# A change to a kernel

A Trainium2 kernel in Tile. Each change is traced through the code before it is run; then its result is given, and at the end why.

## The inputs

From the reference program:

~~~python
D_MODEL = 1024
BATCH = 1
SEQ = 1024
DEPTH = 1
NSA_HEADS = 8
NSA_KV_HEADS = 2
HEAD_DIM = 64
CMP_BLOCK = 32
CMP_STRIDE = 16
CMP_HIDDEN = 256
SEL_BLOCK = 64
N_SEL = 16
WINDOW = 512
Q_BLOCK = 64
FORCE_BONUS = 1e3
NEG_INF = -1e30
ROPE_THETA = 500000.0
ROPE_DIM = HEAD_DIM // 4
SSM_WIDTH = D_MODEL // 2
SSM_GROUP = 16
SSM_GROUPS = SSM_WIDTH // SSM_GROUP
SSM_STATE = 64
D_FF = 4 * D_MODEL
EPS = 1e-6
NSA_WIDTH = NSA_HEADS * HEAD_DIM
KV_WIDTH = NSA_KV_HEADS * HEAD_DIM
SPLITS = (NSA_WIDTH, 6 * KV_WIDTH, 3 * NSA_HEADS, SSM_WIDTH, 2 * D_MODEL)
IN_WIDTH = sum(SPLITS)
kernel_name = "hybrid_nsa_s5_gated_block"
~~~

The reference program's inputs, by name, type and shape:

~~~text
x: float32 [1, 1024, 1024]
norm_mix_g: float32 [1, 1024]
w_in: float32 [1, 1024, 3864]
cmp_pe: float32 [1, 32, 64]
cmp_k_w1: float32 [1, 2048, 256]
cmp_k_w2: float32 [1, 256, 64]
cmp_v_w1: float32 [1, 2048, 256]
cmp_v_w2: float32 [1, 256, 64]
ssm_lam_re: float32 [1, 32, 64]
ssm_lam_im: float32 [1, 32, 64]
ssm_log_step: float32 [1, 32]
ssm_b_re: float32 [1, 32, 64, 16]
ssm_b_im: float32 [1, 32, 64, 16]
ssm_c_re: float32 [1, 32, 16, 64]
ssm_c_im: float32 [1, 32, 16, 64]
ssm_d: float32 [1, 512]
w_attn_branch: float32 [1, 512, 1024]
w_ssm_val: float32 [1, 512, 1024]
w_ssm_gate: float32 [1, 512, 1024]
w_out: float32 [1, 1024, 1024]
norm_mlp_g: float32 [1, 1024]
w_up: float32 [1, 1024, 4096]
w_down: float32 [1, 4096, 1024]
norm_final_g: float32 [1024]
~~~

## The kernel

This version passes the check below. Parts that the changes do not touch are left out, as marked.

~~~python
import math
from contextlib import ExitStack
import numpy as np
import concourse.bass as bass
import concourse.tile as tile
from concourse import mybir
from concourse.masks import make_identity
from concourse._compat import with_exitstack
F32 = mybir.dt.float32
F32R = mybir.dt.float32r
AF = mybir.ActivationFunctionType
ALU = mybir.AluOpType
AX = mybir.AxisListType
PSUM = bass.MemoryType.PSUM
DRAM = bass.MemoryType.DRAM
P = 128
S = 1024
D = 1024
# ... lines 19 to 30 stand in the diff
INV2PI = 1.0 / (2.0 * math.pi)
MAGIC = 12582912.0
PI2 = (6.28125, 1.9350051879882812e-3, 3.0199159819567529e-7)
PI_LO = 3.1415925
def f32(ap):
    return ap.bitcast(F32)
@with_exitstack
def hybrid_block(ctx: ExitStack, tc: tile.TileContext, a: dict, out: bass.AP, dbg=None):
    nc = tc.nc
    V, A, G, T = nc.vector, nc.scalar, nc.gpsimd, nc.tensor
    cpool = ctx.enter_context(tc.tile_pool(name="cpool", bufs=1))
    dram = ctx.enter_context(tc.tile_pool(name="scratch", bufs=1, space=DRAM))
    oppool = ctx.enter_context(tc.tile_pool(name="oppool", bufs=8))
    ident = cpool.tile([P, P], F32, name="ident")
    make_identity(nc, ident)
    identr = cpool.tile([P, P], F32R, name="identr")
    V.tensor_copy(identr, ident)
    g_mix = cpool.tile([P, KD], F32, name="g_mix")
# ... lines 49 to 60 stand in the diff
        return oppool.tile([P, 2, S], F32R, name=name, tag="opT")
    def weights(pool, src, n, hi=None, lo=None):
        raw = pool.tile([P, n], F32, name="raw", tag="raw", bufs=nbuf[0])
        nc.sync.dma_start(raw, src)
        w = pool.tile([P, 2, n], F32R, name="w", tag="w", bufs=nbuf[1])
        (hi or A.copy)(w[:, 0, :], raw)
        (lo or V.tensor_tensor)(w[:, 1, :], raw, f32(w[:, 0, :]), op=ALU.subtract)
        return w
    def mm3(ps, pairs, first=True, last=True):
        n = len(pairs)
        for i, (wh, wl, xh, xl) in enumerate(pairs):
            T.matmul(ps, lhsT=wh, rhs=xh, start=first and i == 0, stop=False)
            T.matmul(ps, lhsT=wl, rhs=xh, start=False, stop=False)
            T.matmul(ps, lhsT=wh, rhs=xl, start=False, stop=last and i == n - 1)
    def rms_rows(pool, xb, jtag, jb):
        junk = pool.tile([P, D], F32, name="junk", tag=jtag, bufs=jb)
        ss = pool.tile([P, 2], F32, name="ss", tag="ss")
        A.activation(junk, xb, AF.Square, accum_out=ss[:, 0:1])
        V.tensor_scalar(ss[:, 1:2], ss[:, 0:1], 1.0 / D, EPS, op0=ALU.mult, op1=ALU.add)
        rstd = pool.tile([P, 1], F32, name="rstd", tag="rstd")
        G.tensor_tensor(rstd, ss[:, 1:2], neghalf, op=ALU.pow)
        return rstd
    def transpose_norm(pool, ppool, xs4, gain, dst, half):
        for k in range(KD):
            pt = ppool.tile([P, 512], F32, name="pt", tag="d")
            for j in range(4):
                T.transpose(pt[:, j * P:(j + 1) * P], xs4[j][:, k * P:(k + 1) * P], ident)
            sl = slice(half * 512, half * 512 + 512)
            A.activation(dst[k][:, 0, sl], pt, AF.Copy, scale=gain[:, k:k + 1])
            V.scalar_tensor_tensor(dst[k][:, 1, sl], pt, gain[:, k:k + 1], f32(dst[k][:, 0, sl]),
                                   op0=ALU.mult, op1=ALU.subtract)
    def merge_unit(dps, pool, f, tag="mst", bufs=2):
        w = weights(wpool, a["w_mg"][f], S, lo=G.tensor_tensor)
        for h in range(2):
            hs = slice(h * 512, h * 512 + 512)
            ps = dps.tile([P, 512], F32, name="ps_m", tag="d")
            mm3(ps, [(w[:, 0, k * P:(k + 1) * P], w[:, 1, k * P:(k + 1) * P], hT[k][:, 0, hs], hT[k][:, 1, hs])
                     for k in range(KD)])
            st = pool.tile([P, 512], F32, name="mst", tag=tag, bufs=bufs)
            A.activation(st, ps, AF.Tanh, scale=0.5)
            (nc.scalar, nc.sync, nc.gpsimd)[MGQ].dma_start(mg_d[f][:, hs], st)
    kvc = cpool.tile([P, 2, 2, 64], F32R, name="kvc")
    vcc = cpool.tile([64, 2, 2, 64], F32R, name="vcc")
    wpool = ctx.enter_context(tc.tile_pool(name="wpool", bufs=1))
# ... lines 105 to 112 stand in the diff
        for b in range(NB):
            xb = tp.tile([P, D], F32, name="xb", tag="pb", bufs=NPB)
            nc.sync.dma_start(xb, a["x"][b * P:(b + 1) * P, :])
            xbs.append(xb)
        nc.scalar.dma_start(g_mix, a["g_mix"])
# ... lines 118 to 124 stand in the diff
            return sp.tile([P, n], F32, name=name)
        lre, lim, lst = sc("lre"), sc("lim"), sc("lst")
        nc.scalar.dma_start(lre, a["lam_re"])
        nc.scalar.dma_start(lim, a["lam_im"])
        nc.scalar.dma_start(lst, a["log_step"])
        bX, bY = (tp.tile([P, 512], F32, name=n, tag="pb", bufs=NPB) for n in ("bX", "bY"))
# ... lines 131 to 135 left out
        dT = sp.tile([16, NG], F32, name="dT")
        nc.scalar.dma_start(dT, a["d_skip"])
        cidx = sp.tile([P, P], F32, name="cidx")
        G.iota(cidx, pattern=[[1, P]], base=0, channel_multiplier=0, allow_small_or_imprecise_dtypes=True)
        def tt(o, x, y, op):
            V.tensor_tensor(o, x, y, op=op)
        def reduce_angle(y, x, n):
            V.tensor_scalar(n, x, INV2PI, MAGIC, op0=ALU.mult, op1=ALU.add)
            V.tensor_scalar(n, n, -MAGIC, None, op0=ALU.add)
            V.scalar_tensor_tensor(y, n, -PI2[0], x, op0=ALU.mult, op1=ALU.add)
# ... lines 146 to 155 left out
        A.activation(tmp, th, AF.Sin, scale=0.5)
# ... lines 157 to 165 left out
        for _ in range(6):
            V.scalar_tensor_tensor(em, em, 2.0, em, op0=ALU.add, op1=ALU.mult)
        er, rr = sc("er"), sc("rr")
        phi = th
        V.tensor_scalar(er, em, 1.0, None, op0=ALU.add)
# ... lines 171 to 173 left out
        V.tensor_scalar(phi, th, 8.0, None, op0=ALU.mult)
# ... lines 175 to 180 left out
        V.scalar_tensor_tensor(qre, cs1, 1.0, em, op0=ALU.add, op1=ALU.mult)
# ... lines 182 to 185 left out
        for t in range(2, 9):
# ... lines 187 to 191 left out
            tt(pi[:, t, :], tmp, tmp2, ALU.add)
# ... lines 193 to 196 left out
        tt(den, den, tmp, ALU.add)
# ... lines 198 to 200 left out
        tt(fre, fre, tmp, ALU.add)
# ... lines 202 to 204 left out
        tt(fim, fim, tmp, ALU.subtract)
        tt(fim, fim, den, ALU.mult)
        lo, hi = slice(0, 64), slice(64, 128)
        V.tensor_scalar(frs[lo], fre[lo], -1.0, None, op0=ALU.mult)
        V.tensor_copy(frs[hi], fre[hi])
        V.tensor_scalar(fis[lo], fim[lo], -1.0, None, op0=ALU.mult)
# ... lines 211 to 217 stand in the diff
        bY3 = bY.rearrange("p (g c) -> p g c", c=16)
        tt(B1, bX3, bc(fre), ALU.mult)
        tt(bt_, bY3, bc(fis), ALU.mult)
        tt(B1, B1, bt_, ALU.add)
        tt(B2, bY3, bc(frs), ALU.mult)
        tt(bt_, bX3, bc(fim), ALU.mult)
        tt(B2, B2, bt_, ALU.subtract)
        a1 = sp.tile([P, 9, NG], F32, name="a1")
        a2 = sp.tile([P, 9, NG], F32, name="a2")
# ... lines 227 to 230 left out
        rvr = sp.tile([P, 8, NG], F32, name="rvr")
        rvi = sp.tile([P, 8, NG], F32, name="rvi")
        for t in range(8):
            G.tensor_copy(rvr[:, 7 - t, :], pr[:, t, :])
            G.tensor_copy(rvi[:, 7 - t, :], pi[:, t, :])
        cR3 = cR.rearrange("p (g c) -> p g c", c=16)
        cI3 = cI.rearrange("p (g c) -> p g c", c=16)
        ddiag = sp.tile([16, NG, 16], F32, name="ddiag")
        V.tensor_tensor(ddiag, dT.unsqueeze(2).to_broadcast([16, NG, 16]),
                        ident[0:16, 0:16].unsqueeze(1).to_broadcast([16, NG, 16]), op=ALU.mult)
        def u_unit(i):
            w = weights(wpool, a["w_u"][i], S)
            ust = tp.tile([P, 8, P], F32, name="ust", tag="ust", bufs=1)
            for h in range(2):
                ps = dps.tile([P, 512], F32, name="ps_u", tag="d")
                mm3(ps, [(w[:, 0, k * P:(k + 1) * P], w[:, 1, k * P:(k + 1) * P],
                          hT[k][:, 0, h * 512:h * 512 + 512], hT[k][:, 1, h * 512:h * 512 + 512]) for k in range(KD)])
                A.copy(ust[:, :, h * 64:h * 64 + 64], ps.rearrange("p (c s) -> p s c", s=8))
            nc.scalar.dma_start(u_d[i], ust)
        def kv_unit(i):
            w = weights(wpool, a["w_kvc"][i], S)
            kst = tp.tile([P, 2, 512], F32, name="kst", tag="ust", bufs=1)
            for h in range(2):
                ps = dps.tile([P, 512], F32, name="ps_k", tag="d")
                mm3(ps, [(w[:, 0, k * P:(k + 1) * P], w[:, 1, k * P:(k + 1) * P],
# ... lines 256 to 371 stand in the diff
            A.copy(y, ps)
            V.tensor_tensor(z, y, y, op=ALU.mult)
            V.tensor_scalar(z, z, 0.044715, 1.0, op0=ALU.mult, op1=ALU.add)
            V.tensor_tensor(z, z, y, op=ALU.mult)
            A.activation(z, z, AF.Tanh, scale=GELU_C)
            V.scalar_tensor_tensor(z, z, 1.0, y, op0=ALU.add, op1=ALU.mult)
# ... lines 378 to 401 stand in the diff
                T.transpose(pt[:, c, :], hg[:, c * P:(c + 1) * P], ident)
            hgT = tp.tile([P, 2, P], F32, name="hgT", tag="t2", bufs=3)
            V.tensor_copy(hgT, pt)
            for g in range(2):
                po = sps.tile([64, 64], F32, name="po", tag="s")
                for c in range(2):
                    T.matmul(po, lhsT=hgT[:, c, g * 64:g * 64 + 64], rhs=wc2[:, i, c, :], start=c == 0, stop=c == 1)
                if i == 1:
# ... lines 410 to 416 stand in the diff
                        V.tensor_tensor(kk[:, 1, dup, :], po, f32(kk[:, 0, dup, :]), op=ALU.subtract)
                    pk = sps.tile([P, 2, 64], F32R, name="pkc", tag="s")
                    for c in range(2):
                        T.transpose(pk[:, c, :], kk[:, c, :, :].rearrange("p e d -> p (e d)"), identr[0:64, 0:64])
                    V.tensor_copy(kvc[:, g, :, :], f32(pk))
        pe2 = sp.tile([P, 16], F32, name="pe2")
        nc.scalar.dma_start(pe2, a["pe2"])
        wc2 = sp.tile([P, 2, 2, 64], F32, name="wc2")
# ... lines 425 to 446 stand in the diff
        ops = st2.enter_context(tc.tile_pool(name="ops", bufs=OB, space=PSUM))
        dps = st2.enter_context(tc.tile_pool(name="dps2", bufs=DB, space=PSUM))
# ... lines 449 to 456 stand in the diff
                        pattern=[[-1, P]], channel_multiplier=1)
        wmask = mp.tile([P, 512], F32, name="wmask")
        G.memset(wmask, 0.0)
        G.affine_select(out=wmask[:, 0:P], in_=wmask[:, 0:P], compare_op=ALU.is_ge, fill=NEG, base=-1,
                        pattern=[[1, P]], channel_multiplier=-1)
        kmask = mp.tile([P, NB, 64], F32, name="kmask")
# ... lines 463 to 520 stand in the diff
            lo_ = ap_.tile([P, 2, 2, P], F32R, name="pl_", tag="pl_", bufs=2)
            A.copy(hi_[0:rows, 0:n], pt_ps[0:rows, 0:n])
            V.tensor_tensor(lo_[0:rows, 0:n], pt_ps[0:rows, 0:n], f32(hi_[0:rows, 0:n]), op=ALU.subtract)
            for i, v in enumerate(vlist):
                T.matmul(o_ps, lhsT=v, rhs=hi_[0:rows, i], start=first and i == 0, stop=False)
                T.matmul(o_ps, lhsT=v, rhs=lo_[0:rows, i], start=False, stop=last and i == n - 1)
        ctxs = {}
        def cmp_probs(g, b):
            qT, gt = ctxs[g, b]["qg"]
            pc_ps = tps.tile([P, 4, 64], F32, name="pc_ps", tag="t")
            for h in range(4):
                for e in range(2):
                    T.matmul(pc_ps[:, h, :], lhsT=qT[:, 0, h, :], rhs=kvc[:, g, e, :], start=e == 0, stop=e == 1)
            pc = ap_.tile([P, 4, 64], F32, name="pc", tag="pc", bufs=2)
            V.tensor_tensor(pc, pc_ps, kmask[:, b, :].unsqueeze(1).to_broadcast([P, 4, 64]), op=ALU.add)
            st = ap_.tile([P, 3, 4], F32, name="st", tag="st", bufs=2)
            V.tensor_reduce(st[:, 0, :], pc, axis=AX.X, op=ALU.max)
            G.tensor_tensor(pc, pc, st[:, 0, :].unsqueeze(2).to_broadcast([P, 4, 64]), op=ALU.subtract)
            A.activation(pc, pc, AF.Exp, scale=0.125)
            V.tensor_reduce(st[:, 1, :], pc, axis=AX.X, op=ALU.add)
            V.reciprocal(st[:, 2, :], st[:, 1, :])
            G.tensor_tensor(st[:, 2, :], st[:, 2, :], gt[:, :, 0], op=ALU.mult)
            G.tensor_tensor(pc, pc, st[:, 2, :].unsqueeze(2).to_broadcast([P, 4, 64]), op=ALU.mult)
# ... lines 544 to 547 left out
        def probs(g, b, hp, br):
            qT, gt = ctxs[g, b]["qg"]
            k0, nk = key_range(b, br)
            w = nk * P
            st = ap_.tile([P, 8, 2], F32, name="sst", tag="sst", bufs=4)
            pp = []
            cuts = [k0 * P] + ([512] if k0 * P < 512 < (b + 1) * P else []) + [(b + 1) * P]
            two = len(cuts) == 3
            for j in range(2):
# ... lines 557 to 563 stand in the diff
                    hf, o = cuts[c] // 512, cuts[c] % 512
                    s_ps = ssp.tile([P, 512], F32, name="s_ps", tag="s")
                    for e in range(2):
                        T.matmul(s_ps[:, 0:n], lhsT=qT[:, 1, h, :], rhs=kT[g, br, hf][:, e, o:o + n],
                                 start=e == 0, stop=e == 1)
# ... lines 569 to 574 left out
                    else:
                        V.tensor_tensor_reduce(s_ps[:, 0:n], s_ps[:, 0:n], msk, 1.0, NEG * 2,
                                               op0=ALU.add, op1=ALU.max, accum_out=sv[:, c:c + 1])
                    pcs.append((s_ps, n))
# ... lines 579 to 595 left out
        def cmp_values(g, b, hp):
# ... lines 597 to 599 left out
            pt = tps.tile([64, 1, 2, P], F32, name="ptc", tag="t")
# ... lines 601 to 603 left out
        def values(g, b, hp, br):
# ... lines 605 to 607 left out
            for i0 in range(0, nk, 2):
                n = min(2, nk - i0)
                pt = tps.tile([P, 2, 2, P], F32, name="pt", tag="t")
# ... lines 611 to 645 left out
        nxt = [N1]
# ... lines 647 to 659 left out
    with ExitStack() as st3:
        dps = st3.enter_context(tc.tile_pool(name="dps3", bufs=8, space=PSUM))
        mpool = st3.enter_context(tc.tile_pool(name="mpool", bufs=8))
        ep = st3.enter_context(tc.tile_pool(name="ep", bufs=5))
# ... lines 664 to 668 left out
        for bt in range(4):
            raw = e4("yraw", (P, 8, P))
# ... lines 671 to 676 left out
        for i in range(4):
            raw, raw2 = e4("araw"), e4("araw2")
# ... lines 679 to 686 left out
        for fp in range(4):
# ... lines 688 to 690 left out
            for i in range(2):
# ... lines 692 to 696 left out
                for h in range(2):
                    hs = slice(h * 512, h * 512 + 512)
                    def proj(w, x):
                        ps = dps.tile([P, 512], F32, name="ps_v", tag="d")
# ... lines 701 to 715 left out
        for b in range(NB):
            if b % 2 == 0:
                x2 = mpool.tile([P, 2, S], F32, name="x2", tag="m")
            xr.append(x2[:, b % 2, :])
            nc.sync.dma_start(xr[b], a["x"][b * P:(b + 1) * P, :])
        for c in range(4):
            ws = [weights(wpool, a["w_out"][c, j], S) for j in range(2)]
            for b in range(NB):
                bs = slice(b * P, b * P + P)
                ps = dps.tile([P, 256], F32, name="ps_o", tag="d")
# ... lines 726 to 730 left out
        for half in range(2):
            xs4 = []
            for j in range(4):
                b = half * 4 + j
                rstd = rms_rows(ep, xr[b], "e4", 5)
# ... lines 736 to 743 left out
        def up(i):
            w = weights(wpool, a["w_up"][i], S)
            act = mpool.tile([P, 2, S], F32R, name="act", tag="m")
            for h in range(2):
                hs = slice(h * 512, h * 512 + 512)
                ps = dps.tile([P, 512], F32, name="ps_up", tag="d")
# ... lines 750 to 757 left out
        def down(i, acts, last):
            ws = [weights(wpool, a["w_down"][2 * i + j], S) for j in range(2)]
            for b in range(NB):
                bs = slice(b * P, b * P + P)
                for c in range(2):
                    cs = slice(c * 512, c * 512 + 512)
                    ps = dps.tile([P, 512], F32, name="ps_dn", tag="d")
                    mm3(ps, [(acts[j][:, 0, bs], acts[j][:, 1, bs], ws[j][:, 0, cs], ws[j][:, 1, cs]) for j in range(2)])
                    V.tensor_tensor(xr[b][:, cs], xr[b][:, cs], ps, op=ALU.add)
                if last:
                    rstd = rms_rows(ep, xr[b], "e4", 5)
                    V.scalar_tensor_tensor(xr[b], xr[b], rstd, gfin, op0=ALU.mult, op1=ALU.mult)
# ... lines 770 to 777 left out
def host_layout(inp):
    f = {k: np.asarray(v) for k, v in inp.items()}
    c = np.ascontiguousarray
    r = {"x": c(f["x"][0])}
    r["g_mix"] = c(f["norm_mix_g"][0].reshape(8, P).T)
    r["g_mlp"] = c(f["norm_mlp_g"][0].reshape(8, P).T)
    r["g_fin"] = c(np.broadcast_to(f["norm_final_g"][None, :], (P, D)))
    w = f["w_in"][0]
    kv0, gt0, u0, m0 = 512, 1280, 1304, 1816
# ... lines 787 to 801 stand in the diff
    r["w_val"] = ktile(f["w_ssm_val"][0], 256)
    r["w_gate"] = ktile(f["w_ssm_gate"][0], 256)
    r["w_ab"] = ktile(f["w_attn_branch"][0], 256)
    r["w_out"] = c(f["w_out"][0].reshape(2, 4, P, 4, 256).transpose(3, 0, 2, 1, 4).reshape(4, 2, P, S))
    r["w_up"] = ktile(f["w_up"][0], P)
    r["w_down"] = c(f["w_down"][0].reshape(32, P, D))
    w1 = np.stack([f["cmp_k_w1"][0], f["cmp_v_w1"][0]])
    r["w_c1"] = c(w1.reshape(2, 8, 2, P, 256).transpose(0, 1, 3, 2, 4).reshape(2, 8, P, 512))
    w2 = np.stack([f["cmp_k_w2"][0], f["cmp_v_w2"][0]])
    r["w_c2"] = c(w2.reshape(2, 2, P, 64).transpose(2, 0, 1, 3))
    r["pe2"] = c(f["cmp_pe"][0].reshape(16, 2, 64).transpose(1, 2, 0).reshape(P, 16))
    def dup(x, y):
        return c(np.concatenate([x, y], axis=0))
    for n, k in (("lam_re", "ssm_lam_re"), ("lam_im", "ssm_lam_im")):
        r[n] = dup(f[k][0].T, f[k][0].T)
    r["log_step"] = c(np.broadcast_to(f["ssm_log_step"][0][None, :], (P, NG)))
    br = f["ssm_b_re"][0].transpose(1, 0, 2).reshape(64, 512)
    bi = f["ssm_b_im"][0].transpose(1, 0, 2).reshape(64, 512)
    r["b_ri"], r["b_ir"] = dup(br, bi), dup(bi, br)
    cr = f["ssm_c_re"][0].transpose(2, 0, 1).reshape(64, 512)
# ... lines 822 to 825 left out
    ang = np.arange(S, dtype=np.float32)[:, None] * inv[None, :].astype(np.float32)
# ... lines 827 to 842 left out
~~~

## The check

Each version is built for the chip and then run in the instruction-level simulator with its race detector on. The run must end, and the outputs must be finite and agree with the reference within bounds. A version can fail by a data race, a semaphore race, a deadlock, NaN or inf, wrong values, a read of memory that it has not written, or a refusal by the build. The simulator fills memory that was never written with NaN and refuses most reads of bytes that still belong to an earlier tile. Tile gives a tile its slot at its first write; tiles of one tag take their slots in the order in which the code first writes them, while other ready work may be reordered; a deadlock over slots is found when the kernel is built.

## Change 1, to the kernel above

~~~diff
--- before.py
+++ after.py
@@ -19,12 +19,12 @@
 NB = 8
 KD = 8
 NG = 32
-QW = 524
-HW = QW // 2
+QW = (256, 268)
 NEG = -1e30
 SB, CB, OB, NM, LA, PB = 4, 2, 1, 10, 2, 4
-BF, N1, NR, NPB = 0, 4, 2, 10
-ATQ, MGQ, DB, MI, UR = 1, 0, 1, 0, 0
+BF, N1, NR, NPB = 0, 4, 2, 9
+ATQ, MGQ, DB, MI, PW = 1, 1, 1, 0, 6
+DP1, SP1, NKQ, NVV = 3, 5, 2, 1
 MORDER = [f for i in range(8) for f in (i, 8 + i)]
 EPS = 1e-6
 GELU_C = math.sqrt(2.0 / math.pi)
@@ -49,12 +49,19 @@
     g_mlp = cpool.tile([P, KD], F32, name="g_mlp")
     neghalf = cpool.tile([P, 1], F32, name="neghalf")
     G.memset(neghalf, -0.5)
+    anym = cpool.tile([P, 1], F32, name="anym")
+    G.memset(anym, 1.0)
+    G.affine_select(out=anym, in_=anym, compare_op=ALU.is_ge, fill=0.0, base=-31,
+                    pattern=[[0, 1]], channel_multiplier=1)
+    gates = cpool.tile([P, 2, NB, 4, 3], F32, name="gates")
     def dtile(shape, name):
         return dram.tile(list(shape), F32, name=name)
     u_d = [dtile([P, 8, P], f"u_d{i}") for i in range(4)]
     y_d = [dtile([8, 16, 8, P], f"y_d{i}") for i in range(4)]
     kv_d = [dtile([P, 2, 512], f"kv_d{i}") for i in range(2)]
-    qkv_d = [[dtile([P, QW], f"qkv_d{g}_{b}") for b in range(NB)] for g in range(2)]
+    q_d = [[dtile([P, 2, 2, 2, P], f"q_d{g}_{b}") for b in range(NB)] for g in range(2)]
+    k_d = [[dtile([P, 2, 2, P], f"k_d{g}_{b}") for b in range(NB)] for g in range(2)]
+    v_d = [[dtile([P, 2, 2, 64], f"v_d{g}_{b}") for b in range(NB)] for g in range(2)]
     at_d = [dtile([2, P, S], f"at_d{i}") for i in range(4)]
     mg_d = [dtile([P, S], f"mg_d{i}") for i in range(16)]
     def operand(name):
@@ -105,8 +112,8 @@
     nbuf = [NR, 4]
     hT = [operand(f"hT{k}") for k in range(KD)]
     with ExitStack() as st1:
-        dps = st1.enter_context(tc.tile_pool(name="dps", bufs=3, space=PSUM))
-        sps = st1.enter_context(tc.tile_pool(name="sps", bufs=5, space=PSUM))
+        dps = st1.enter_context(tc.tile_pool(name="dps", bufs=DP1, space=PSUM))
+        sps = st1.enter_context(tc.tile_pool(name="sps", bufs=SP1, space=PSUM))
         sp = st1.enter_context(tc.tile_pool(name="sp", bufs=1))
         tp = st1.enter_context(tc.tile_pool(name="tp", bufs=2))
         xbs = []
@@ -118,7 +125,7 @@
         nc.scalar.dma_start(g_mlp, a["g_mlp"])
         for half in range(2):
             for xb in xbs[half * 4:half * 4 + 4]:
-                rstd = rms_rows(tp, xb, "t4", 2)
+                rstd = rms_rows(tp, xb, "pb", NPB)
                 V.tensor_scalar(xb, xb, rstd, None, op0=ALU.mult)
             transpose_norm(tp, dps, xbs[half * 4:half * 4 + 4], g_mix, hT, half)
         def sc(name, n=NG):
@@ -211,7 +218,7 @@
         V.tensor_copy(fis[hi], fim[hi])
         B1 = sp.tile([P, NG, 16], F32, name="B1")
         B2 = sp.tile([P, NG, 16], F32, name="B2")
-        bt_ = tp.tile([P, NG, 16], F32, name="bt_", tag="t4")
+        bt_ = tp.tile([P, NG, 16], F32, name="bt_", tag="pb", bufs=NPB)
         def bc(x):
             return x.unsqueeze(2).to_broadcast([P, NG, 16])
         bX3 = bX.rearrange("p (g c) -> p g c", c=16)
@@ -256,116 +263,152 @@
                           hT[k][:, 0, h * 512:h * 512 + 512], hT[k][:, 1, h * 512:h * 512 + 512]) for k in range(KD)])
                 A.copy(kst[:, :, h * 256:h * 256 + 256], ps.rearrange("p (m r) -> p r m", r=2))
             nc.scalar.dma_start(kv_d[i], kst)
+        rope = sp.tile([P, NB, 2, 16], F32, name="rope")
+        nc.scalar.dma_start(rope, a["rope"])
+        def rotate(dst, src, n, b):
+            tC = tp.tile([P, 4, 16], F32, name="tC", tag="tC")
+            tS = tp.tile([P, 4, 16], F32, name="tS", tag="tS")
+            for t, r in ((tC, 0), (tS, 1)):
+                G.tensor_tensor(t[:, 0:n, :], src[:, :, 0:16], rope[:, b, r, :].unsqueeze(1).to_broadcast([P, n, 16]),
+                                op=ALU.mult)
+            G.tensor_tensor(dst[:, :, 0:8], tC[:, 0:n, 0:8], tS[:, 0:n, 8:16], op=ALU.subtract)
+            G.tensor_tensor(dst[:, :, 8:16], tC[:, 0:n, 8:16], tS[:, 0:n, 0:8], op=ALU.add)
+        def q_out(g, b, ps):
+            q = tp.tile([P, 2, 4, 64], F32, name="q", tag="qk", bufs=NKQ)
+            p3 = ps.rearrange("p (h d) -> p h d", d=64)
+            A.copy(q[:, 0], p3)
+            A.copy(q[:, 1, :, 16:64], p3[:, :, 16:64])
+            rotate(q[:, 1], q[:, 0], 4, b)
+            pt = dps.tile([P, 2, 2, P], F32, name="pq", tag="d")
+            for r in range(2):
+                for hp in range(2):
+                    T.transpose(pt[:, r, hp, :], q[:, r, 2 * hp:2 * hp + 2, :].rearrange("p h d -> p (h d)"), ident)
+            qT = tp.tile([P, 2, 2, 2, P], F32R, name="qTs", tag="qTs", bufs=1)
+            for o, (x, y) in enumerate(((slice(0, 64), slice(64, 128)), (slice(64, 128), slice(0, 64)))):
+                A.copy(qT[x, :, :, o, :], pt[x])
+                V.tensor_tensor(qT[y, :, :, o, :], pt[x], f32(qT[x, :, :, o, :]), op=ALU.subtract)
+            nc.sync.dma_start(q_d[g][b], f32(qT))
+        def kv_out(g, b, ps):
+            k = tp.tile([P, 2, 64], F32, name="k", tag="kk2", bufs=NKQ)
+            p3 = ps[:, 0:256].rearrange("p (j d) -> p j d", d=64)
+            A.copy(k, p3[:, 0:2, :])
+            rotate(k, k, 2, b)
+            A.activation(gates[:, g, b], ps[:, 256:268].rearrange("p (h j) -> p h j", j=3), AF.Tanh, scale=0.5)
+            vt = tp.tile([P, 2, 2, 64], F32R, name="vts", tag="vts", bufs=2)
+            A.copy(vt[:, :, 0, :], p3[:, 2:4, :])
+            V.tensor_tensor(vt[:, :, 1, :], p3[:, 2:4, :], f32(vt[:, :, 0, :]), op=ALU.subtract)
+            nc.sync.dma_start(v_d[g][b], f32(vt))
+            kd = tp.tile([P, 2, 2, 64], F32, name="kd", tag="kd", bufs=NKQ)
+            V.tensor_copy(kd, k.unsqueeze(2).to_broadcast([P, 2, 2, 64]))
+            pt = dps.tile([P, 2, P], F32, name="pk", tag="d")
+            for j in range(2):
+                T.transpose(pt[:, j, :], kd[:, j].rearrange("p e d -> p (e d)"), ident)
+            kk = tp.tile([P, 2, 2, P], F32R, name="kTs", tag="kTs", bufs=1)
+            A.copy(kk[:, :, 0, :], pt)
+            V.tensor_tensor(kk[:, :, 1, :], pt, f32(kk[:, :, 0, :]), op=ALU.subtract)
+            nc.sync.dma_start(k_d[g][b], f32(kk))
         def qkv_half(g, c):
-            ws = [weights(wpool, a["w_qkv"][g, c, j], 4 * HW) for j in range(2)]
+            n = QW[c]
+            ws = [weights(wpool, a["w_q" if c == 0 else "w_kv"][g, j], 4 * n) for j in range(2)]
             for b in range(NB):
-                stg = tp.tile([P, HW], F32, name="stg", tag="stg", bufs=1)
-                ps = dps.tile([P, HW], F32, name="ps_a", tag="d")
+                ps = dps.tile([P, n], F32, name="ps_a", tag="d")
                 mm3(ps, [(hT[k][:, 0, b * P:(b + 1) * P], hT[k][:, 1, b * P:(b + 1) * P],
-                          ws[k // 4][:, 0, (k % 4) * HW:(k % 4) * HW + HW],
-                          ws[k // 4][:, 1, (k % 4) * HW:(k % 4) * HW + HW]) for k in range(KD)])
-                A.copy(stg, ps)
-                nc.scalar.dma_start(qkv_d[g][b][:, c * HW:c * HW + HW], stg)
+                          ws[k // 4][:, 0, (k % 4) * n:(k % 4) * n + n],
+                          ws[k // 4][:, 1, (k % 4) * n:(k % 4) * n + n]) for k in range(KD)])
+                (q_out, kv_out)[c](g, b, ps)
         def qkv_group(g):
             for c in range(2):
                 qkv_half(g, c)
+        def pair(n0, n1, w=P):
+            t = tp.tile([P, 2, 4, w], F32, name=n0 + n1, tag="pb", bufs=NPB)
+            return t[:, 0], t[:, 1]
         def s5_prep(bt):
-            gs = slice(bt * 8, bt * 8 + 8)
-            x = tp.tile([P, 8, P], F32, name="ang", tag="t4")
-            V.tensor_tensor(x, phi[:, gs].unsqueeze(2).to_broadcast([P, 8, P]),
-                            cidx.unsqueeze(1).to_broadcast([P, 8, P]), op=ALU.mult)
-            n = tp.tile([P, 8, P], F32, name="angn", tag="t4")
+            gs = slice(bt * 4, bt * 4 + 4)
+            x = tp.tile([P, 4, P], F32, name="ang", tag="t4")
+            V.tensor_tensor(x, phi[:, gs].unsqueeze(2).to_broadcast([P, 4, P]),
+                            cidx.unsqueeze(1).to_broadcast([P, 4, P]), op=ALU.mult)
+            n = tp.tile([P, 4, P], F32, name="angn", tag="t4")
             reduce_angle(x, x, n)
-            sinT = tp.tile([P, 8, P], F32, name="sinT", tag="pb", bufs=NPB)
-            cosT = tp.tile([P, 8, P], F32, name="cosT", tag="pb", bufs=NPB)
+            sinT, cosT = pair("sinT", "cosT")
             A.activation(sinT, x, AF.Sin)
             A.activation(n, x, AF.Sin, scale=0.5)
             V.tensor_tensor(n, n, n, op=ALU.mult)
             V.tensor_scalar(cosT, n, -2.0, 1.0, op0=ALU.mult, op1=ALU.add)
             def c4(c3):
-                return c3[:, gs, :].unsqueeze(2).to_broadcast([P, 8, 9, 16])
-            def p4(t3, n=9):
-                return t3[:, :, gs].rearrange("p t g -> p g t").unsqueeze(3).to_broadcast([P, 8, n, 16])
-            vv = tp.tile([P, 8, 9, 16], F32, name="vv", tag="vv", bufs=1)
-            vt = tp.tile([P, 8, 9, 16], F32, name="vt", tag="t4")
+                return c3[:, gs, :].unsqueeze(2).to_broadcast([P, 4, 9, 16])
+            def p4(t3):
+                return t3[:, :, gs].rearrange("p t g -> p g t").unsqueeze(3).to_broadcast([P, 4, 9, 16])
+            vv = tp.tile([P, 4, 9, 16], F32, name="vv", tag="vv", bufs=NVV)
+            vt = tp.tile([P, 4, 9, 16], F32, name="vt", tag="t4")
             V.tensor_tensor(vv, c4(cR3), p4(a1), op=ALU.mult)
             V.tensor_tensor(vt, c4(cI3), p4(a2), op=ALU.mult)
             V.tensor_tensor(vv, vv, vt, op=ALU.add)
-            vw = tp.tile([P, 8, 8, 16], F32, name="vw", tag="pb", bufs=NPB)
+            vw_, krow_ = pair("vw", "krow")
+            vw = vw_.rearrange("p g (t c) -> p g t c", c=16)
             A.copy(vw[0:64], vv[64:128, :, 1:9, :])
             A.activation(vw[64:128], vv[0:64, :, 1:9, :], AF.Copy, scale=-1.0)
             def r4(t3):
-                return t3[:, :, gs].rearrange("p t g -> p g t").unsqueeze(2).to_broadcast([P, 8, 16, 8])
-            wq = tp.tile([P, 8, 16, 8], F32, name="wq", tag="t4")
-            wq2 = tp.tile([P, 8, 16, 8], F32, name="wq2", tag="t4")
-            V.tensor_tensor(wq, B1[:, gs, :].unsqueeze(3).to_broadcast([P, 8, 16, 8]), r4(rvr), op=ALU.mult)
-            V.tensor_tensor(wq2, B2[:, gs, :].unsqueeze(3).to_broadcast([P, 8, 16, 8]), r4(rvi), op=ALU.mult)
+                return t3[:, :, gs].rearrange("p t g -> p g t").unsqueeze(2).to_broadcast([P, 4, 16, 8])
+            wq = tp.tile([P, 4, 16, 8], F32, name="wq", tag="t4")
+            wq2 = tp.tile([P, 4, 16, 8], F32, name="wq2", tag="t4")
+            V.tensor_tensor(wq, B1[:, gs, :].unsqueeze(3).to_broadcast([P, 4, 16, 8]), r4(rvr), op=ALU.mult)
+            V.tensor_tensor(wq2, B2[:, gs, :].unsqueeze(3).to_broadcast([P, 4, 16, 8]), r4(rvi), op=ALU.mult)
             V.tensor_tensor(wq, wq, wq2, op=ALU.add)
-            w1 = tp.tile([P, 8, P], F32, name="w1s", tag="pb", bufs=NPB)
-            w2 = tp.tile([P, 8, P], F32, name="w2s", tag="pb", bufs=NPB)
-            for h in range(2):
-                pw = sps.tile([P, 4, P], F32, name="pw", tag="s")
-                for j in range(4):
-                    T.transpose(pw[:, j, :], wq[:, h * 4 + j, :, :].rearrange("p c s -> p (c s)"), ident)
-                hs = slice(h * 4, h * 4 + 4)
-                A.copy(w1[:, hs, :], pw)
-                A.copy(w2[:, hs, 0:64], pw[:, :, 64:128])
-                A.activation(w2[:, hs, 64:128], pw[:, :, 0:64], AF.Copy, scale=-1.0)
-            krow = tp.tile([16, 8, 8, 16], F32, name="krow", tag="pb", bufs=NPB)
-            for h in range(2):
-                pk = sps.tile([16, 4, P], F32, name="pk", tag="s")
-                for j in range(4):
-                    g = h * 4 + j
-                    T.matmul(pk[:, j, :], lhsT=B1[:, bt * 8 + g, :],
-                             rhs=vv[:, g, 0:8, :].rearrange("p t c -> p (t c)"), start=True, stop=True)
-                A.copy(krow[:, h * 4:h * 4 + 4, :, :], pk.rearrange("p g (t c) -> p g t c", c=16))
+            w1, w2 = pair("w1s", "w2s")
+            pw = sps.tile([P, 4, P], F32, name="pw", tag="s")
+            for j in range(4):
+                T.transpose(pw[:, j, :], wq[:, j, :, :].rearrange("p c s -> p (c s)"), ident)
+            A.copy(w1, pw)
+            A.copy(w2[:, :, 0:64], pw[:, :, 64:128])
+            A.activation(w2[:, :, 64:128], pw[:, :, 0:64], AF.Copy, scale=-1.0)
+            krow = krow_[0:16].rearrange("p g (t c) -> p g t c", c=16)
+            pk = sps.tile([16, 4, P], F32, name="pk", tag="s")
+            for j in range(4):
+                T.matmul(pk[:, j, :], lhsT=B1[:, bt * 4 + j, :],
+                         rhs=vv[:, j, 0:8, :].rearrange("p t c -> p (t c)"), start=True, stop=True)
+            A.copy(krow, pk.rearrange("p g (t c) -> p g t c", c=16))
             V.tensor_tensor(krow[:, :, 0, :], krow[:, :, 0, :], ddiag[:, gs, :], op=ALU.add)
-            tz = tp.tile([P, 8, 8, 16], F32, name="tz", tag="pb", bufs=NPB)
-            G.memset(tz, 0.0)
-            tzv = tz.rearrange("(i s) g t c -> i s g t c", s=8)
+            tz_, U = pair("tz", "U")
+            G.memset(tz_, 0.0)
+            tzv = tz_.rearrange("(i s) g (t c) -> i s g t c", s=8, c=16)
             for s in range(8):
                 nc.sync.dma_start(tzv[:, s, :, s:8, :], krow[:, :, 0:8 - s, :])
-            return sinT, cosT, vv, vw, w1, w2, tz
+            return sinT, cosT, vv, vw, w1, w2, tz_, U
         def s5_main(bt, tabs):
-            sinT, cosT, vv, vw, w1, w2, tz = tabs
-            U = tp.tile([P, 8, P], F32, name="U", tag="pb", bufs=NPB)
-            nc.sync.dma_start(U, u_d[bt].rearrange("(g i) s c -> (i s) g c", i=16))
-            cG = tp.tile([P, 8, P + 1], F32, name="cG", tag="pb", bufs=NPB)
-            sG = tp.tile([P, 8, P + 1], F32, name="sG", tag="pb", bufs=NPB)
+            sinT, cosT, vv, vw, w1, w2, tz, U = tabs
+            g0 = bt % 2 * 4
+            nc.sync.dma_start(U, u_d[bt // 2][g0 * 16:g0 * 16 + 64].rearrange("(g i) s c -> (i s) g c", i=16))
+            cG, sG = pair("cG", "sG", P + 1)
             G.memset(cG[:, :, 0:1], 0.0)
             G.memset(sG[:, :, 0:1], 0.0)
-            for h in range(2):
-                hs = slice(h * 4, h * 4 + 4)
-                p1 = sps.tile([P, 4, P], F32, name="p1", tag="s")
-                p2 = sps.tile([P, 4, P], F32, name="p2", tag="s")
-                for j in range(4):
-                    g = h * 4 + j
-                    T.matmul(p1[:, j, :], lhsT=w1[:, g, :], rhs=U[:, g, :], start=True, stop=True)
-                    T.matmul(p2[:, j, :], lhsT=w2[:, g, :], rhs=U[:, g, :], start=True, stop=True)
-                x1 = tp.tile([P, 4, P], F32, name="x1", tag="t2", bufs=3)
-                x2 = tp.tile([P, 4, P], F32, name="x2", tag="t2", bufs=3)
-                V.tensor_tensor(x1, p1, cosT[:, hs, :], op=ALU.mult)
-                V.tensor_tensor(x2, p2, sinT[:, hs, :], op=ALU.mult)
-                V.tensor_tensor(x1, x1, x2, op=ALU.add)
-                gg = tp.tile([P, 4, P], F32, name="gg", tag="t2", bufs=3)
-                for j in range(4):
-                    g = bt * 8 + h * 4 + j
-                    V.tensor_tensor_scan(gg[:, j, :], rr[:, g:g + 1].to_broadcast([P, P]), x1[:, j, :], 0.0,
-                                         op0=ALU.mult, op1=ALU.add)
-                V.tensor_tensor(cG[:, hs, 1:P + 1], gg, cosT[:, hs, :], op=ALU.mult)
-                V.tensor_tensor(sG[:, hs, 1:P + 1], gg, sinT[:, hs, :], op=ALU.mult)
-                py = sps.tile([P, 4, P], F32, name="py", tag="s")
-                for j in range(4):
-                    g = h * 4 + j
-                    T.matmul(py[:, j, :], lhsT=tz[:, g, :, :].rearrange("p t c -> p (t c)"), rhs=U[:, g, :],
-                             start=True, stop=False)
-                    T.matmul(py[:, j, :], lhsT=vv[:, g, 1:9, :].rearrange("p t c -> p (t c)"), rhs=cG[:, g, 0:P],
-                             start=False, stop=False)
-                    T.matmul(py[:, j, :], lhsT=vw[:, g, :, :].rearrange("p t c -> p (t c)"), rhs=sG[:, g, 0:P],
-                             start=False, stop=True)
-                ysb = gelu(tp, py, [P, 4, P], "t2", 3)
-                for t in range(8):
-                    nc.sync.dma_start(y_d[bt][hs, :, t, :].rearrange("g i c -> i g c"), ysb[t * 16:(t + 1) * 16])
+            p1 = sps.tile([P, 4, P], F32, name="p1", tag="s")
+            p2 = sps.tile([P, 4, P], F32, name="p2", tag="s")
+            for g in range(4):
+                T.matmul(p1[:, g, :], lhsT=w1[:, g, :], rhs=U[:, g, :], start=True, stop=True)
+                T.matmul(p2[:, g, :], lhsT=w2[:, g, :], rhs=U[:, g, :], start=True, stop=True)
+            x1 = tp.tile([P, 4, P], F32, name="x1", tag="t2", bufs=3)
+            x2 = tp.tile([P, 4, P], F32, name="x2", tag="t2", bufs=3)
+            V.tensor_tensor(x1, p1, cosT, op=ALU.mult)
+            V.tensor_tensor(x2, p2, sinT, op=ALU.mult)
+            V.tensor_tensor(x1, x1, x2, op=ALU.add)
+            gg = tp.tile([P, 4, P], F32, name="gg", tag="t2", bufs=3)
+            for j in range(4):
+                g = bt * 4 + j
+                V.tensor_tensor_scan(gg[:, j, :], rr[:, g:g + 1].to_broadcast([P, P]), x1[:, j, :], 0.0,
+                                     op0=ALU.mult, op1=ALU.add)
+            V.tensor_tensor(cG[:, :, 1:P + 1], gg, cosT, op=ALU.mult)
+            V.tensor_tensor(sG[:, :, 1:P + 1], gg, sinT, op=ALU.mult)
+            py = sps.tile([P, 4, P], F32, name="py", tag="s")
+            for g in range(4):
+                T.matmul(py[:, g, :], lhsT=tz[:, g, :], rhs=U[:, g, :], start=True, stop=False)
+                T.matmul(py[:, g, :], lhsT=vv[:, g, 1:9, :].rearrange("p t c -> p (t c)"), rhs=cG[:, g, 0:P],
+                         start=False, stop=False)
+                T.matmul(py[:, g, :], lhsT=vw[:, g, :, :].rearrange("p t c -> p (t c)"), rhs=sG[:, g, 0:P],
+                         start=False, stop=True)
+            ysb = gelu(tp, py, [P, 4, P], "t2", 3)
+            for t in range(8):
+                nc.sync.dma_start(y_d[bt // 2][g0:g0 + 4, :, t, :].rearrange("g i c -> i g c"),
+                                  ysb[t * 16:(t + 1) * 16])
         def gelu(pool, ps, shape, tag, bufs):
             y = pool.tile(shape, F32, name="gy", tag=tag, bufs=bufs)
             z = pool.tile(shape, F32, name="gz", tag=tag, bufs=bufs)
@@ -378,24 +421,26 @@
             V.tensor_scalar(z, z, 0.5, None, op0=ALU.mult)
             return z
         def compress(i):
-            kc2 = tp.tile([P, 2, 512], F32, name="kc2", tag="t4")
+            kc2 = tp.tile([P, 2, 512], F32, name="kc2", tag="pb", bufs=NPB)
             for r in range(2):
                 nc.sync.dma_start(kc2[r * 64:(r + 1) * 64], kv_d[i][:, r, :].rearrange("(g d) m -> d g m", g=2))
-            xj = tp.tile([P, 16, 2, 64], F32, name="xj", tag="xj", bufs=1)
-            G.memset(xj[:, :, :, 63:64], 0.0)
-            for g in range(2):
-                for jh in range(2):
+            xj = []
+            for jh in range(2):
+                xh = tp.tile([P, 8, 2, 64], F32, name="xj", tag="pb", bufs=NPB)
+                G.memset(xh[:, :, :, 63:64], 0.0)
+                for g in range(2):
                     src = kc2[:, g, jh * 8:jh * 8 + 504].rearrange("p (n j) -> p j n", j=8)
-                    V.tensor_tensor(xj[:, jh * 8:jh * 8 + 8, g, 0:63], src,
+                    V.tensor_tensor(xh[:, :, g, 0:63], src,
                                     pe2[:, jh * 8:jh * 8 + 8].unsqueeze(2).to_broadcast([P, 8, 63]), op=ALU.add)
+                xj.append(xh)
             ph = sps.tile([P, 256], F32, name="ph", tag="s")
             for q in range(8):
                 w1r = tp.tile([P, 512], F32, name="w1r", tag="w1r", bufs=2)
                 nc.sync.dma_start(w1r, a["w_c1"][i, q])
                 for jj in range(2):
                     j = q * 2 + jj
-                    T.matmul(ph, lhsT=xj[:, j, :, :].rearrange("p g n -> p (g n)"), rhs=w1r[:, jj * 256:jj * 256 + 256],
-                             start=j == 0, stop=j == 15)
+                    T.matmul(ph, lhsT=xj[j // 8][:, j % 8, :, :].rearrange("p g n -> p (g n)"),
+                             rhs=w1r[:, jj * 256:jj * 256 + 256], start=j == 0, stop=j == 15)
             hg = gelu(tp, ph, [P, 256], "t2", 3)
             pt = sps.tile([P, 2, P], F32, name="pth", tag="s")
             for c in range(2):
@@ -410,7 +455,7 @@
                     V.tensor_copy(vcc[:, g, 0, :], po)
                     V.tensor_tensor(vcc[:, g, 1, :], po, f32(vcc[:, g, 0, :]), op=ALU.subtract)
                 else:
-                    kk = tp.tile([64, 2, 2, 64], F32R, name="kkc", tag="kkc")
+                    kk = tp.tile([64, 2, 2, 64], F32R, name="kkc", tag="kkc", bufs=1)
                     for dup in range(2):
                         V.tensor_copy(kk[:, 0, dup, :], po)
                     for dup in range(2):
@@ -425,22 +470,18 @@
         nc.scalar.dma_start(wc2, a["w_c2"])
         for i in range(4):
             u_unit(i)
+        dense = [lambda: kv_unit(0), lambda: kv_unit(1), lambda: qkv_half(0, 0), lambda: qkv_half(0, 1),
+                 lambda: compress(0), lambda: compress(1), lambda: qkv_half(1, 0), lambda: qkv_half(1, 1)]
         tabs = s5_prep(0)
-        for i in range(2):
-            kv_unit(i)
-        s5_main(0, tabs)
-        tabs = s5_prep(1)
-        s5_main(1, tabs)
-        qkv_group(0)
-        tabs = s5_prep(2)
-        for i in range(2):
-            compress(i)
-        s5_main(2, tabs)
-        tabs = s5_prep(3)
-        s5_main(3, tabs)
-        qkv_group(1)
+        for i in range(8):
+            nxt = s5_prep(i + 1) if i < 7 else None
+            dense[i]()
+            s5_main(i, tabs)
+            tabs = nxt
+        G.tensor_scalar(gates, gates, 0.5, 0.5, op0=ALU.mult, op1=ALU.add)
+        G.tensor_scalar(gates[:, :, 0, :, 0], gates[:, :, 0, :, 0], anym, None, op0=ALU.mult)
         for f in MORDER[:N1]:
-            merge_unit(dps, tp, f, "t2", 3)
+            merge_unit(dps, tp, f, "mst1", 1)
     with ExitStack() as st2:
         ssp = st2.enter_context(tc.tile_pool(name="ssp", bufs=SB, space=PSUM))
         tps = st2.enter_context(tc.tile_pool(name="tps", bufs=CB, space=PSUM))
@@ -449,8 +490,6 @@
         kp = st2.enter_context(tc.tile_pool(name="kp", bufs=6))
         ap_ = st2.enter_context(tc.tile_pool(name="ap_", bufs=1))
         mp = st2.enter_context(tc.tile_pool(name="mp", bufs=1))
-        rope = mp.tile([P, NB, 2, 16], F32, name="rope")
-        nc.sync.dma_start(rope, a["rope"])
         cmask = mp.tile([P, 512], F32, name="cmask")
         G.memset(cmask, 0.0)
         G.affine_select(out=cmask[:, 384:512], in_=cmask[:, 384:512], compare_op=ALU.is_ge, fill=NEG, base=0,
@@ -463,58 +502,20 @@
         G.memset(kmask, 0.0)
         G.affine_select(out=kmask, in_=kmask, compare_op=ALU.is_ge, fill=NEG, base=-31,
                         pattern=[[P, NB], [-16, 64]], channel_multiplier=1)
-        anym = mp.tile([P, 1], F32, name="anym")
-        G.memset(anym, 1.0)
-        G.affine_select(out=anym, in_=anym, compare_op=ALU.is_ge, fill=0.0, base=-31,
-                        pattern=[[0, 1]], channel_multiplier=1)
         kT = {}
         vT = {}
         def prep(g, b):
-            raw = ap_.tile([P, QW], F32, name="qraw", tag="qraw", bufs=1)
-            nc.sync.dma_start(raw, qkv_d[g][b])
-            q3 = raw[:, 0:256].rearrange("p (h d) -> p h d", d=64)
-            r3 = raw[:, 0:384].rearrange("p (h d) -> p h d", d=64)
-            qs = ap_.tile([P, 2, 4, 2, 64], F32R, name="qs", tag="qs", bufs=1)
-            A.copy(qs[:, 0, :, 0, :], q3)
-            G.tensor_tensor(qs[:, 0, :, 1, :], q3, f32(qs[:, 0, :, 0, :]), op=ALU.subtract)
+            qT = ap_.tile([P, 2, 4, P], F32R, name="qT", tag="qT", bufs=2)
+            nc.sync.dma_start(f32(qT), q_d[g][b].rearrange("p r i o t -> p r (i o) t"))
             vt = kp.tile([P, 2, 2, 64], F32R, name="vt", tag="vt", bufs=9)
-            v3 = raw[:, 384:512].rearrange("p (j d) -> p j d", d=64)
-            A.copy(vt[:, :, 0, :], v3)
-            G.tensor_tensor(vt[:, :, 1, :], v3, f32(vt[:, :, 0, :]), op=ALU.subtract)
-            vT[g, b] = vt
-            gt = ap_.tile([P, 4, 3], F32, name="gt", tag="gt", bufs=2)
-            A.activation(gt, raw[:, 512:524].rearrange("p (h j) -> p h j", j=3), AF.Tanh, scale=0.5)
-            G.tensor_scalar(gt, gt, 0.5, 0.5, op0=ALU.mult, op1=ALU.add)
-            if b == 0:
-                G.tensor_scalar(gt[:, :, 0], gt[:, :, 0], anym, None, op0=ALU.mult)
-            tC = ap_.tile([P, 6, 16], F32, name="tC", tag="tC", bufs=1)
-            tS = ap_.tile([P, 6, 16], F32, name="tS", tag="tS", bufs=1)
-            G.tensor_tensor(tC, r3[:, :, 0:16], rope[:, b, 0, :].unsqueeze(1).to_broadcast([P, 6, 16]), op=ALU.mult)
-            G.tensor_tensor(tS, r3[:, :, 0:16], rope[:, b, 1, :].unsqueeze(1).to_broadcast([P, 6, 16]), op=ALU.mult)
-            G.tensor_tensor(r3[:, :, 0:8], tC[:, :, 0:8], tS[:, :, 8:16], op=ALU.subtract)
-            G.tensor_tensor(r3[:, :, 8:16], tC[:, :, 8:16], tS[:, :, 0:8], op=ALU.add)
-            A.copy(qs[:, 1, :, 0, :], q3)
-            G.tensor_tensor(qs[:, 1, :, 1, :], q3, f32(qs[:, 1, :, 0, :]), op=ALU.subtract)
-            kk = ap_.tile([P, 2, 2, 2, 64], F32R, name="kk", tag="kk", bufs=1)
-            k3 = raw[:, 256:384].rearrange("p (j d) -> p j d", d=64)
-            k4 = k3.unsqueeze(2).to_broadcast([P, 2, 2, 64])
-            A.copy(kk[:, :, 0, :, :], k4)
-            G.tensor_tensor(kk[:, :, 1, :, :], k4, f32(kk[:, :, 0, :, :]), op=ALU.subtract)
-            qT = ap_.tile([P, 2, 4, P], F32R, name="qT", tag="qT", bufs=2)
-            for r in range(2):
-                pq = tps.tile([P, 4, P], F32R, name="pq", tag="t")
-                for h in range(4):
-                    T.transpose(pq[:, h, :], qs[:, r, h, :, :].rearrange("p e d -> p (e d)"), identr)
-                A.copy(qT[:, r, :, :], f32(pq))
-            pk = tps.tile([P, 4, P], F32R, name="pk", tag="t")
-            for j in range(4):
-                T.transpose(pk[:, j, :], kk[:, j // 2, j % 2, :, :].rearrange("p e d -> p (e d)"), identr)
             hf, o = b // 4, (b % 4) * P
             for j in range(2):
                 if b % 4 == 0:
                     kT[g, j, hf] = kp.tile([P, 2, 512], F32R, name="kT", tag="kT", bufs=6)
-                A.copy(kT[g, j, hf][:, :, o:o + P], f32(pk[:, 2 * j:2 * j + 2, :]))
-            return qT, gt
+                nc.sync.dma_start(f32(kT[g, j, hf][:, :, o:o + P]), k_d[g][b][:, j])
+            nc.sync.dma_start(f32(vt), v_d[g][b])
+            vT[g, b] = vt
+            return qT, gates[:, g, b]
         def pv(o_ps, pt_ps, vlist, first, last, rows=P):
             n = len(vlist)
             hi_ = ap_.tile([P, 2, 2, P], F32R, name="ph_", tag="ph_", bufs=2)
@@ -557,7 +558,7 @@
                 h = hp * 2 + j
                 sv = st[:, :, j]
                 p = ap_.tile([P, S if w > 640 else 640], F32, name="p", tag="p" if w > 640 else "pw",
-                             bufs=PB if w > 640 else 4)
+                             bufs=PB if w > 640 else PW)
                 pcs = []
                 for c in range(len(cuts) - 1):
                     n = cuts[c + 1] - cuts[c]
@@ -787,15 +788,14 @@
     def ktile(m, n):
         kk, cc = m.shape
         return c(m.reshape(kk // P, P, cc // n, n).transpose(2, 1, 0, 3).reshape(cc // n, P, kk // P * n))
-    wq = []
+    wq, wk = [], []
     for g in range(2):
-        cols = [w[:, g * 256:g * 256 + 256]]
-        for j in (2, 4, 3, 5):
-            cols.append(w[:, kv0 + j * 128 + g * 64:kv0 + j * 128 + g * 64 + 64])
+        wq.append(w[:, g * 256:g * 256 + 256].reshape(2, 4, P, 256).transpose(0, 2, 1, 3).reshape(2, P, 1024))
+        cols = [w[:, kv0 + j * 128 + g * 64:kv0 + j * 128 + g * 64 + 64] for j in (2, 4, 3, 5)]
         cols.append(w[:, gt0 + g * 12:gt0 + g * 12 + 12])
         m = np.concatenate(cols, axis=1)
-        wq.append(m.reshape(2, 4, P, 2, HW).transpose(3, 0, 2, 1, 4).reshape(2, 2, P, 4 * HW))
-    r["w_qkv"] = c(np.stack(wq))
+        wk.append(m.reshape(2, 4, P, 268).transpose(0, 2, 1, 3).reshape(2, P, 1072))
+    r["w_q"], r["w_kv"] = c(np.stack(wq)), c(np.stack(wk))
     r["w_kvc"] = ktile(w[:, kv0:kv0 + 256], P)
     r["w_u"] = ktile(w[:, u0:u0 + 512], P)
     r["w_mg"] = ktile(w[:, m0:m0 + 2048], P)
~~~

### Trace

1. Hunks in order.
- Constants: `QW` becomes a tuple, `NPB` goes 10 to 9, `UR` is dropped, and `PW`, `DP1`, `SP1`, `NKQ`, `NVV` appear, with `NVV` = 1.
- Persistent tiles: `anym` moves to `cpool`, where `gates` is new; `qkv_d` splits into `q_d`, `k_d`, `v_d`.
- PSUM pools `dps`/`sps` take 3 and 5 banks.
- Norm: the `junk` tile moves from tag `t4` to `pb`. `bt_` moves to `pb`.
- QKV: new `rotate`, `q_out`, `kv_out` with tags `tC`, `tS`, `qk`, `qTs`, `kk2`, `vts`, `kd`, `kTs`.
- S5: groups come in fours; `pair` makes one `pb` tile for two names; `vv` takes `bufs=NVV`; `U` is part of a prep tile.
- `compress`: `kc2` and two `xj` halves move to `pb`; `kkc` takes one slot.
- Driver loop: `s5_prep(i + 1)`, then `dense[i]()`, then `s5_main(i, tabs)`. `merge_unit` uses `mst1`.
- Phase 2: `prep` only loads. `p` uses `PW`. The host splits `w_q` and `w_kv`.

2. PSUM count: `DP1, SP1 = 3, 5` is 8 banks, as before. `pq` is [P,2,2,128] fp32 = 2048 B, one bank; `pk` in `kv_out` is 1024 B; `ps_a` is at most 268*4 = 1072 B. In each `q_out` call, `ps_a` and `pq` hold two of three `d` slots. The reads of `ps_a` through `p3` need no later `d` tile, so it frees. Closed.

3. Norm: does `junk` in `pb` block? Eight `xb` tiles hold 8 of 9 slots and the first `junk` takes the ninth. `A.activation(junk, xb, AF.Square, ...)` is its only printed access, so it frees at once and the next `junk` takes the same slot. Eight trips work.

4. `q_out` data: the transpose of heads 2hp and 2hp+1 puts the even head on partitions 0..63 and the odd one on 64..127. With x = 0:64, o = 0, `A.copy(qT[x, :, :, o, :], pt[x])` writes the high part and the V subtraction writes the low part on 64:128. With o = 1 the roles swap, so that head has its low part on partitions 0..63. `kk` holds k duplicated over both halves (`k.unsqueeze(2)`), and `kvc` is likewise duplicated through `dup`, so either order of high and low sums to the same score. Every byte of `qT` is written. The V subtraction has one PSUM input and one SBUF input, which respects the limit of one PSUM tensor. G reads `q`, `rope` and `k` in SBUF only.

5. `rotate`: channels 0..15 of `q[:, 1]` come from `dst[:, :, 0:8]` and `dst[:, :, 8:16]`, and 16..63 from the copy. For k, `dst` is `src`, but `tC` and `tS` are computed before the overwrite. `rope` is loaded into `sp` before use. Host shapes: 4*256 = 1024 and 4*268 = 1072 match `4 * n`. Columns 2,4,3,5 give two k then two v blocks, as `p3[:, 0:2]` and `p3[:, 2:4]` read them. Values hold.

6. S5 driver, trip i = 0. Before the loop, `tabs = s5_prep(0)` writes the sole `vv` slot: `vv = tp.tile([P, 4, 9, 16], F32, name="vv", tag="vv", bufs=NVV)`, `NVV` = 1. The tile is returned in `tabs`. Its last readers are in `s5_main(0, tabs)`: `T.matmul(py[:, g, :], lhsT=vv[:, g, 1:9, :]...`.
The loop calls `s5_prep(1)` first. Its first write of `vv`, `V.tensor_tensor(vv, c4(cR3), p4(a1), op=ALU.mult)`, needs the slot of `vv(0)`, hence the end of the `py(0)` matmuls.

7. Question: can the scheduler pull `s5_main(0)` ahead, so that `vv(0)` frees? `py(0)` is a tile of tag `s`. Tag `s` tiles are first written in code order: pw(0), pk(0), pw(1), pk(1), p1(0), p2(0), py(0). The first write of pk(1) is `T.matmul(pk[:, j, :], lhsT=B1[...], rhs=vv[:, j, 0:8, :]...`, which reads `vv(1)`. So p1(0), p2(0) and py(0) cannot take a slot until `vv(1)` is written. The chain is: vv(1) waits for the release of vv(0); that waits for py(0); py(0) comes after pk(1) in its tag; pk(1) reads vv(1). It closes on itself. Five `s` slots do not help, since the order is the obstacle, not the count.

8. A second path gives the same cycle through `pb`. The order there is sin/cos(1), vw/krow(1), w1/w2(1), tz/U(1), then cG/sG(0). The first write of vw(1), `A.copy(vw[0:64], vv[64:128, :, 1:9, :])`, reads vv(1). py(0) reads `cG`, whose tile follows vw(1) in the tag. Even if tag `s` gave way, `pb` would hold it.
The former driver ran `s5_main(0, tabs)` before `s5_prep(1)`, so one `vv` slot sufficed there.

9. `pb` count at i = 4, were `vv` free. prep(4) holds 4 tiles (sin/cos, vw/krow, w1/w2, tz/U) and prep(5) holds 4 more, 8 in all. `compress(0)` adds `kc2` as the ninth; the first `xj` needs a tenth, while `kc2` is still to be read by `V.tensor_tensor(xh[:, :, g, 0:63], src, ...)`. The w1/w2(4) tile could free only after p1(4), but p1(4) follows `ph` in tag `s`, and `ph` reads `xj`. 8 + 3 = 11 against `NPB` = 9, a second cycle. At trips without `compress`, 8 + 1 (cG/sG) = 9 fits exactly.

10. Tags `t4` and `t2`: in prep, `ang`, `angn`, `vt`, `wq`, `wq2` pass through two slots; each frees before the third is needed. `t2` is unchanged in kind. No cycle there.

11. Phase 2: `prep` loads `f32(qT)` from `q_d` with `(i o)` merged, index i*2+o equal to head 2hp+o. `kT` slices and `vt` are loaded whole. `gates` are scaled once on G before phase 2, and `[:, :, 0, :, 0]` masks b = 0 only, as before. The space total cannot be formed from the printed lines, since some tiles are left out; the visible changes halve several S5 tiles.

12. Weighing: the values and operands hold up as far as printed. The `vv` cycle at trip 0 is fixed by tag order and arises on every schedule; the `pb` overflow at trip 4 comes behind it. Both concern slots, so the build should find them before any simulation. The forecast is a deadlock over the single `vv` slot.

Verdict before the run: it deadlocks (chance of passing: 4 in 100).

### Result

The version deadlocked.

~~~text
DeadlockException: Deadlock detected!
Tile w1r_2222 (needed by I-2223, InstDMACopy from kernel.py::439) is waiting for a slot of tag 'w1r' (without tag= or offset=, a tile's tag is its name) of pool 'tp' (bufs=2); all of that tag's slots are held by w1r_2214, w1r_2218.
Tile vv_853 (needed by I-855, InstTensorTensor from kernel.py::343) is waiting for a slot of tag 'vv' (without tag= or offset=, a tile's tag is its name) of pool 'tp' (bufs=1); all of that tag's slots are held by vv_800.
Tile wq2_862 (needed by I-864, InstTensorTensor from kernel.py::355) is waiting for a slot of tag 't4' of pool 'tp' (bufs=2); all of that tag's slots are held by vt_854, wq_861.
Tile w_8210 (needed by I-8211, InstTensorCopy from kernel.py::73) is waiting for a slot of tag 'w' (without tag= or offset=, a tile's tag is its name) of pool 'wpool' (bufs=4); all of that tag's slots are held by w_7966, w_8027, w_8088, w_8149.
Tile raw_8330 (needed by I-8331, InstDMACopy from kernel.py::71) is waiting for a slot of tag 'raw' (without tag= or offset=, a tile's tag is its name) of pool 'wpool' (bufs=2); all of that tag's slots are held by raw_8208, raw_8269.
If the tiles on a line above must be live at the same time, raise bufs= for their tag or give some of them another tag.
  line 839, in kernel: with tile.TileContext(nc) as tc:
~~~

## Trying a fix

Steps 6 and 7 found this: vv_853 waits on vv_800 with `bufs=1`. The other lines queue behind it. Step 9's `pb` excess, 11 against 9, needs `dense[i]()` before `s5_prep(i + 1)`. `NKQ` = 1 offsets the 2304 B of a second `vv` slot.

~~~diff
--- before.py
+++ after.py
@@ -25,5 +25,5 @@
 BF, N1, NR, NPB = 0, 4, 2, 9
 ATQ, MGQ, DB, MI, PW = 1, 1, 1, 0, 6
-DP1, SP1, NKQ, NVV = 3, 5, 2, 1
+DP1, SP1, NKQ, NVV = 3, 5, 1, 2
 MORDER = [f for i in range(8) for f in (i, 8 + i)]
 EPS = 1e-6
@@ -475,6 +475,6 @@
         tabs = s5_prep(0)
         for i in range(8):
+            dense[i]()
             nxt = s5_prep(i + 1) if i < 7 else None
-            dense[i]()
             s5_main(i, tabs)
             tabs = nxt
~~~

Two `vv` slots hold both preparations. `compress` then peaks at 4 + 3 = 7 `pb` tiles, and two preparations with `cG`/`sG` at 4 + 4 + 1 = 9, exactly `NPB`. One slot for `qk`, `kk2` and `kd` returns 3584 B against the 2304 B added; each such tile is used up within its block. The left-out space total and never-run operand forms in the new DMA path remain the main risks, so passing is somewhat likelier than not. Chance of passing: 66 in 100.

The patched version passed the check.

The pass confirms that both slot waits are closed; the pieces were not run apart, nor was the patched version run on a chip. It cures the fault for the check and keeps `s5_prep(i + 1)` ahead of `s5_main(i, tabs)`. It gives up the second `qk`, `kk2` and `kd` slots. "needs `dense[i]()` before" is too strong: by step 9's count, `NPB` = 11 would also supply the slots, though the printed lines do not show that two more `pb` slots of 4128 B each fit in SBUF. The `NKQ` cut offsets an unproven space shortage.

## Why change 1 failed

The rule that decides the case comes from the check: tiles of one tag are first written in the order in which the code writes them. Free slots of a tag therefore do not let a later consumer pass an earlier tile that cannot yet be written. Before the change, `s5_main(0, tabs)` stood before `s5_prep(1)`, so the table's readers never stood behind the next preparation.

On a chip. The build stops while the instructions are being ordered, so no program exists and nothing reaches a chip.

The trace in hindsight. The forecast was right; steps 6 and 7 decided it.

Step 10 is too broad. The two `t4` slots make no cycle of their own, and the patched version keeps them, but "each frees before the third is needed" does not hold while `vv` is stalled. The message shows `vt_854` and `wq_861` holding both slots against `wq2_862`, and that wait blocks `pw(1)`, which also stands before `py(0)`.

Step 9's 8 + 3 = 11 against 9 recounts correctly, but no run reached that wait: the patched order removes it, since `compress(0)` now comes before prep(5). The pass bears out that the remaining `pb` tiles fit 9 slots, and that the values of steps 4 and 5 agree with the reference within bounds.

To carry over. When a change prepares the next iteration before the current one is consumed, count each table's slots for two live iterations. Then check, in every shared tag, whether the consumer's tiles stand behind next-iteration tiles that need the held slot, and whether work placed between the two needs slots of its own.
